# A change to a kernel

A Trainium2 kernel in Tile. Each change is traced through the code before it is run; then its result is given, and at the end why.

## The inputs

From the reference program:

~~~python
D_MODEL = 2048
BATCH = 1
SEQ = 512
DEPTH = 1
CTX_LEN = 256
GRID_W = 64
N_DIR = 2
D_MIX = D_MODEL
SSD_WIDTH = D_MIX // 2
GDN_WIDTH = D_MIX - SSD_WIDTH
SSD_HEAD_DIM = 64
SSD_HEADS = SSD_WIDTH // SSD_HEAD_DIM
SSD_GROUPS = 2
SSD_HEADS_PER_GROUP = SSD_HEADS // SSD_GROUPS
SSD_STATE = 128
SSD_CONV_DIM = SSD_WIDTH + 2 * SSD_GROUPS * SSD_STATE
GDN_HEAD_DIM = 128
GDN_HEADS = GDN_WIDTH // GDN_HEAD_DIM
GDN_CONV_DIM = 3 * GDN_WIDTH
CONV_K = 5
CHUNK = 128
EPS = 1e-6
OFF_XBC = D_MIX
OFF_DT = OFF_XBC + SSD_CONV_DIM
OFF_QKV = OFF_DT + N_DIR * SSD_HEADS
OFF_BETA = OFF_QKV + GDN_CONV_DIM
OFF_ALPHA = OFF_BETA + N_DIR * GDN_HEADS
IN_DIM = OFF_ALPHA + N_DIR * GDN_HEADS
DEPTH_2 = 2
N_MEM = 256
W_MEM = D_MODEL // 4
W_CONV = (D_MODEL - W_MEM) // 2
W_DIFF = D_MODEL - W_MEM - W_CONV
W_MIX = W_CONV + W_DIFF + W_MEM
CONV_GROUP_DIM = 128
CONV_GROUPS = W_CONV // CONV_GROUP_DIM
CONV_WIDTH = 3
DIFF_V_DIM = 128
DIFF_HALF_DIM = 64
MEM_HEAD_DIM = 128
def setup_inputs(seed=0):
    out = dict(first_inputs(seed))
    for name, value in second_inputs(seed + 1).items():
        if name != "x":
            out[name + "_2"] = value
    return out
def setup_inputs(seed=0):
    import zlib
    import numpy as np
    out = dict(_drawn_inputs(seed))
    spreads = {}
    factors = {'c_ctx': 3.634,
     'b_ada': 3.205,
     'conv_ssd_b': 5.177,
     'ssd_d': 3.224,
     'ssd_norm_w': 2.763,
     'gdn_norm_w': 4.775,
     'conv_b_2': 6.095,
     'diff_q_norm_g_2': 7.679,
     'diff_k_norm_g_2': 8.0,
     'lambda_k2_2': 5.373,
     'diff_head_norm_g_2': 7.5,
     'mem_norm_g_2': 8.0,
     'mem_q_norm_g_2': 8.0,
     'mem_k_norm_g_2': 8.0}
    for name, (base, spread) in spreads.items():
        noise = np.random.default_rng([zlib.crc32(name.encode()), seed]).standard_normal(out[name].shape)
        drawn = base * np.exp(spread * noise) if base else spread * noise
        out[name] = jnp.asarray(drawn.astype(out[name].dtype))
    for name, factor in factors.items():
        out[name] = (out[name] * factor).astype(out[name].dtype)
    return out
~~~

## The kernel

This version passes the check below. Parts that the changes do not touch are left out, as marked.

~~~python
import math
from functools import partial
from itertools import chain, zip_longest
from contextlib import ExitStack, contextmanager
import numpy as np
import concourse.bass as bass
import concourse.tile as tile
from concourse import mybir
F32 = mybir.dt.float32
F32R = mybir.dt.float32r
I32 = mybir.dt.int32
AF = mybir.ActivationFunctionType
ALU = mybir.AluOpType
AX = mybir.AxisListType
ADD, SUB, MUL, MAX, MIN = ALU.add, ALU.subtract, ALU.mult, ALU.max, ALU.min
P = 128
D = 2048
KT = 16
SEQ, CTX = 512, 256
EPS = 1e-6
GH = 8
AHEAD = {"ada": 200, "mem": 300, "A": 300, "z": 300, "S": 300, "C": 150, "o1": 300, "tm": 300, "fm": 300, "o2": 300}
ZFILL = {"keys": 2, "keys end": 2, "head": 1, "group": 2, "pair": (2, 2, 2, 4)}
# ... lines 24 to 30 stand in the diff
    m = {"ident": i == j, "LS": -1.0 * (i > j), "US": -1.0 * (i < j), "LI": i >= j, "UI": i <= j}
# ... lines 32 to 43 stand in the diff
    e2[np.arange(48), np.arange(48)] = 1.0
    e2[64 + np.arange(48), np.arange(48)] = 1.0
    sel = (np.arange(P)[:, None] % 32 == np.arange(2)[None, :]).astype(np.float32)
    return np.concatenate([cst, dist, e2, cut, sel], axis=1).astype(np.float32)
COLS = {}
_n = 0
for _name, _w in (
    ("pre", 16), ("post", 16), ("ssdn", 8), ("gdnn", 1), ("c", 16), ("cc", 16), ("bada", 48),
    ("dsk", 8), ("ng", 32), ("mng", 32), ("cw2", 36), ("cb2", 12),
    ("dqg", 2), ("dkg", 2), ("dhg", 2), ("mqg", 2), ("mkg", 2),
    ("csw", 60), ("csb", 12), ("cgw", 120),
):
# ... lines 56 to 58 left out
def lay_out(inp):
    a = {k: np.asarray(v) for k, v in inp.items()}
    def tiles(v):
        return v.reshape(-1, P).T
    def fm(w):
        n = w.shape[1] // P
        return np.ascontiguousarray(w.reshape(2, 8, P, n, P).transpose(3, 0, 2, 1, 4)).reshape(n, 2, P, 1024)
    def tm(w, g):
        n = w.shape[1] // g
        return np.ascontiguousarray(w.reshape(8, 2, P, n, g).transpose(3, 0, 2, 1, 4)).reshape(n, 8, P, 2 * g)
    o = {}
    o["xT"] = np.ascontiguousarray(a["x"][0].T).reshape(KT, P, SEQ)
    o["cT"] = np.ascontiguousarray(a["ctx"][0].T.reshape(8, 2, P, CTX).transpose(0, 2, 1, 3)).reshape(8, P, 512)
    o["mT"] = np.ascontiguousarray(a["mem_2"][0].T.reshape(8, 2, P, 256).transpose(0, 2, 1, 3)).reshape(8, P, 512)
    cw2 = a["conv_w_2"].reshape(2 * 3 * 6, P).T
    dup = lambda v: np.concatenate([v, v], axis=1).T
    cols = [
        tiles(a["pre_norm_w"]), tiles(a["post_norm_w"]), tiles(a["ssd_norm_w"]), tiles(a["gdn_norm_w"]),
        tiles(a["c"]), tiles(a["c_ctx"]), tiles(a["b_ada"]), tiles(np.repeat(a["ssd_d"][0], 64)), tiles(a["norm_g_2"]), tiles(a["mem_norm_g_2"]),
        cw2, tiles(a["conv_b_2"]), dup(a["diff_q_norm_g_2"]), dup(a["diff_k_norm_g_2"]),
        a["diff_head_norm_g_2"].T, a["mem_q_norm_g_2"].T, a["mem_k_norm_g_2"].T,
        tiles(a["conv_ssd_w"]), tiles(a["conv_ssd_b"]), tiles(a["conv_gdn_w"]),
    ]
    o["cols"] = np.ascontiguousarray(np.concatenate(cols, axis=1))
    db, gb = a["ssd_dt_bias"][0], a["gdn_dt_bias"][0]
    da, ga = a["ssd_a_log"][0], a["gdn_a_log"][0]
    o["rowp"] = np.concatenate(
        [db[0], gb[0], db[1], gb[1], da[0], ga[0], da[1], ga[1]]
        + [a[n][l] for l in range(2) for n in ("lambda_q1_2", "lambda_k1_2", "lambda_q2_2", "lambda_k2_2")]
    )[None, :].copy()
    w = a["w_in"][0]
    small = np.concatenate([w[:, 3584:3600], w[:, 6704:6712], w[:, 3600:3616], w[:, 6712:6720], w[:, 6688:6704]], axis=1)
    o["w_small"] = np.ascontiguousarray(small.reshape(2, 8, P, 64).transpose(0, 2, 1, 3)).reshape(2, P, 512)
    o["w_in"] = fm(np.concatenate([w[:, :3584], w[:, 3616:6688]], axis=1))
    o["w_out"] = fm(a["w_out"][0])
    wa = a["w_ada"][0].reshape(KT, P, 6, 1024)
    o["w_ada"] = np.ascontiguousarray(wa.transpose(2, 0, 1, 3))
    for l in range(2):
# ... lines 97 to 99 left out
        o[f"w_fm{l}"] = fm(np.concatenate([w[:, :3072], w[:, 5376:6144], w[:, 6656:]], axis=1))
        o[f"w_mkv{l}"] = tm(a["w_mem_kv_2"][l], 512)
        o[f"w_o{l}"] = fm(a["w_out_2"][l])
    o["cst"] = shape_constants()
    return o
class K:
    def __init__(self, tc, I, out):
        self.tc, self.nc, self.I, self.out = tc, tc.nc, I, out
        self.st, self.ld = tc.nc.scalar, tc.nc.sync
        self.queue = []
        self.part = "A"
# ... lines 111 to 125 left out
    def split(self, hi, lo, src, eng=None):
        nc = self.nc
        nc.scalar.copy(hi, src)
# ... lines 129 to 138 left out
    def proj_fm(self, outs, src, m=P, halves=(0, 1)):
        nc = self.nc
        for half in halves:
            hi, lo = self.wpiece(src[half], 8 * m)
            for ps, xh, xl in outs:
                for k in range(8):
                    kk = 8 * half + k
                    s = slice(k * m, (k + 1) * m)
# ... lines 147 to 149 left out
    def proj_tm(self, pss, src, g, xh, xl):
        nc = self.nc
        for pc in range(8):
            hi, lo = self.wpiece(src[pc], 2 * g)
            for t, ps in enumerate(pss):
                ts = slice(t * P, (t + 1) * P)
                for k in range(2):
                    kk = 2 * pc + k
                    s = slice(k * g, (k + 1) * g)
# ... lines 159 to 161 left out
    def psum(self, tag, name=None):
        return self.pp.tile([P, 512], F32, tag=tag, name=name or tag)
    def big(self, name, dt=F32):
        return self.xy.tile([P, 512], dt, tag="xy", name=name)
    def tmp(self, name, dt=F32):
        return self.wk.tile([P, 512], dt, tag="t", name=name)
    def small(self, shape, name):
        one = name in ("rx", "rt")
        return self.sm.tile(shape, F32, tag=f"{name}{int(np.prod(shape[1:]))}", name=name, bufs=1 if one else 2)
    def transposes(self, ps, src, n=4):
        for m in range(n):
            self.nc.tensor.transpose(ps[:, m * P:(m + 1) * P], src[:, m * P:(m + 1) * P], self.C["ident"])
    def rsqrt_small(self, out, src, scale, n):
        v, sh = self.nc.vector, list(out.shape)
        f = lambda t: t if len(sh) == 2 else t.rearrange("p (a b) -> p a b", a=sh[1])
        m = int(np.prod(sh[1:]))
        x, t = f(self.small([P, m], "rx")), f(self.small([P, m], "rt"))
        e = f(self.sm.tile([P, m], I32, tag=f"i{m}", name="ri", bufs=1))
        v.tensor_scalar(out=x, in0=src, scalar1=scale, scalar2=EPS, op0=MUL, op1=ADD)
# ... lines 181 to 190 left out
    def m4(self, name):
        return self.C[name].rearrange("p (o j) -> p o j", o=1).to_broadcast([P, 4, P])
    def first(self, out, src):
        with self.tc.high_priority(4000):
            self.nc.sync.dma_start(out=out, in_=src)
    def setup(self, ctx):
        nc, tc, I = self.nc, self.tc, self.I
        self.cp = ctx.enter_context(tc.tile_pool(name="cp", bufs=1))
        self.wst = ctx.enter_context(tc.tile_pool(name="wst", bufs=3))
        self.xy = ctx.enter_context(tc.tile_pool(name="xy", bufs=48))
        self.sm = ctx.enter_context(tc.tile_pool(name="sm1", bufs=4))
        self.dr = ctx.enter_context(tc.tile_pool(name="dr", bufs=1, space=bass.MemoryType.DRAM))
        self.cols = self.cp.tile([P, COLS["csw"]], F32, name="cols")
        self.first(self.cols, I["cols"][:, :COLS["csw"]])
        ident = self.cp.tile([P, P], F32, name="ident")
        self.first(ident, I["cst"][:, :P])
# ... lines 207 to 213 stand in the diff
        nc, I = self.nc, self.I
        nm = len(NCONST) * P
        def load(t, src):
            nc.sync.dma_start(out=t, in_=src)
            return t
# ... lines 219 to 227 stand in the diff
        nc.vector.tensor_scalar(out=self.negc, in0=self.negc, scalar1=-1.0, scalar2=None, op0=MUL)
        self.e2 = self.cp1.tile([P, 48], F32R, name="e2")
        nc.vector.tensor_copy(self.e2, load(self.tmp("e2r")[:, :48], I["cst"][:, nm + 896:nm + 944]))
        self.hcw = self.cp1.tile([P, 192], F32, name="hcw")
        cw = load(self.tmp("cw")[:, :192], I["cols"][:, COLS["csw"]:])
        nc.vector.tensor_scalar(out=self.hcw, in0=cw, scalar1=0.5, scalar2=None, op0=MUL)
        self.hcb = self.hcw[:, 60:72]
        lamv = load(self.tmp("lamr"), I["rowp"][:, 96:].to_broadcast([P, 512])).rearrange("p (a b d) -> p a b d", a=4, b=2)
        lm = self.wk.tile([P, 4, 64], F32, tag="t", name="lm")
        nc.vector.tensor_tensor(out=lm, in0=lamv[:, :, 0, :], in1=lamv[:, :, 1, :], op=MUL)
        ls = self.cp1.tile([P, 4], F32, name="ls")
        nc.vector.tensor_reduce(out=ls, in_=lm, axis=AX.X, op=ADD)
        le = self.cp1.tile([P, 4], F32, name="le")
        nc.scalar.activation(out=le, in_=ls, func=AF.Exp)
        self.nlam = self.cp.tile([P, 2], F32, name="nlam")
        self.lam_init = [0.8 - 0.6 * float(np.exp(-0.3 * l)) for l in range(2)]
# ... lines 244 to 249 left out
        ps = self.psum("g", "rsc")
# ... lines 251 to 258 left out
    def rstd_diag(self, sq, n, width, dg, cols=None):
# ... lines 260 to 263 left out
        for c in range(t):
            nc.vector.tensor_scalar(out=dg[:, c * P:(c + 1) * P], in0=self.C["ident"], scalar1=cols[:, c:c + 1], scalar2=None, op0=MUL)
        return dg
    def rstd_rows(self, dg, out):
        nc, n = self.nc, dg.shape[1]
        ps = self.psum("g", "rs")
        nc.tensor.matmul(ps[:, :n], lhsT=self.ones, rhs=dg, start=True, stop=True)
        nc.scalar.copy(out, ps[:, :n])
    def ada_setup(self):
# ... lines 273 to 277 left out
        th = self.cp1.tile([P, 32], F32, name="cth")
# ... lines 279 to 284 left out
        self.mod = self.cp1.tile([P, 32, 2], F32, name="mod")
        self.am = self.cp1.tile([P, KT, 2], F32, name="am")
    def ada_chunk(self, cch):
        nc = self.nc
        pss = [self.psum("ch", "ada") for _ in range(2)]
        for q in range(KT // 4):
            raws = []
            for k in range(4 * q, 4 * q + 4):
                with self.tc.high_priority(AHEAD["ada"]):
                    raw = self.wk.tile([P, 1024], F32, tag="ar", name="ar")
                    nc.sync.dma_start(out=raw, in_=self.I["w_ada"][cch, k])
# ... lines 296 to 307 left out
        for r, ps in zip(rows, pss):
            nc.scalar.copy(r, ps)
        yield
        tp = self.psum("g", "adat")
        for h in range(2):
            for t in range(4):
                c = 2 * (4 * h + t)
                nc.tensor.matmul(tp[:, c:c + 2], lhsT=rows[h][:, t * P:(t + 1) * P], rhs=self.sel32, start=True, stop=True)
        m = self.mod[:, cch * 8:(cch + 1) * 8, :]
        c0 = COLS["bada"] + cch * 8
        b = self.cols[:, c0:c0 + 8].rearrange("p (t o) -> p t o", o=1).to_broadcast([P, 8, 2])
        nc.vector.tensor_tensor(out=m, in0=tp[:, :16].rearrange("p (t s) -> p t s", s=2), in1=b, op=ADD)
    def gate_acc(self, i):
        nc = self.nc
        acc = self.wk.tile([P, 512], F32, tag="gacc", name="gacc")
        for k in range(KT):
            w = self.wk.tile([P, 512], F32, tag="gw", name="gw")
            nc.sync.dma_start(out=w, in_=self.I["w_ada"][4 + i // 2, k][:, (i % 2) * 512:(i % 2 + 1) * 512])
# ... lines 326 to 333 left out
        ps = self.psum("g", "gate")
# ... lines 335 to 339 left out
    def mem_prep(self):
        nc = self.nc
        self.mh, self.ml = [], []
        for t in range(8):
            x = self.tmp("mT")
            with self.tc.high_priority(AHEAD["mem"]):
                nc.sync.dma_start(out=x, in_=self.I["mT"][t])
# ... lines 347 to 359 left out
    def mem_proj(self, l, i, name):
        nc = self.nc
        pss = [self.psum("mm", name) for _ in range(2)]
        for pc in range(8):
            with self.tc.high_priority(AHEAD["mem"]):
# ... lines 365 to 367 left out
                nc.gpsimd.dma_start(out=raw, in_=self.I[f"w_mkv{l}"][i][pc])
                for k in range(2):
                    s, g = slice(k * 512, (k + 1) * 512), self.col("mng", l * 16 + 2 * pc + k)
                    nc.scalar.activation(out=hi[:, s], in_=raw[:, s], func=AF.Copy, scale=g)
                    nc.vector.scalar_tensor_tensor(out=lo[:, s], in0=raw[:, s], scalar=g, in1=hi[:, s].bitcast(F32), op0=MUL, op1=SUB)
            for t, ps in enumerate(pss):
                ts = slice(t * P, (t + 1) * P)
                for k in range(2):
                    kk, s = 2 * pc + k, slice(k * 512, (k + 1) * 512)
# ... lines 377 to 381 left out
    def mem_k(self, l):
# ... lines 383 to 386 left out
        for t in range(2):
            ss = self.small([P, 4], "mkss")
            for h in range(4):
                j = self.junk()
                nc.scalar.activation(out=j, in_=pss[t][:, h * P:(h + 1) * P], func=AF.Square,
                                     scale=self.mr[:, t:t + 1], accum_out=ss[:, h:h + 1])
# ... lines 393 to 396 left out
            nc.vector.tensor_tensor(out=kt.rearrange("p (h j) -> p h j", h=4), in0=pss[t].rearrange("p (h j) -> p h j", h=4),
                                    in1=r.rearrange("p (h o) -> p h o", o=1).to_broadcast([P, 4, P]), op=MUL)
# ... lines 399 to 409 left out
    def mem_v(self, l):
# ... lines 411 to 413 left out
        for t in range(2):
            e = self.tmp("mve")
            nc.scalar.activation(out=e, in_=pss[t], func=AF.Copy, scale=self.mr[:, t:t + 1])
            self.store(mvd[:, t, :], e)
    def junk(self):
        return self.wk.tile([P, P], F32, tag="junk", name="junk", bufs=2)
    def load_x(self):
# ... lines 421 to 423 left out
        for src, n, out, acc in (("cT", 8, self.cts, self.cacc), ("xT", 16, self.xts, self.xacc)):
            for t in range(n):
                big = src == "xT" and t < 15
                m = self.big("xT") if big else self.wk.tile([P, 512], F32, tag="xT2" if src == "xT" else "cT", name=src)
                nc.sync.dma_start(out=m, in_=self.I[src][t])
# ... lines 429 to 484 left out
        for half in range(2):
# ... lines 486 to 499 left out
    def tables(self, ph, ps):
# ... lines 501 to 511 left out
        T = lambda name, w=48: (self.ts if name in ("sp", "ncum", "dtd") else self.tb).tile([P, w, n], F32, tag=f"tab{name}{ph.name}", name=name)
# ... lines 513 to 532 left out
        sp = T("sp")
        nc.vector.scalar_tensor_tensor(out=sp, in0=x1, scalar=0.0, in1=pl, op0=MAX, op1=ADD)
        be = T("be", 16)
        nc.scalar.activation(out=be, in_=v[:, 48:64, :], func=AF.Tanh, scale=0.5)
        nc.vector.tensor_scalar(out=be, in0=be, scalar1=0.5, scalar2=0.5, op0=MUL, op1=ADD)
        G = W("G")
        negc = self.negc.rearrange("p (c o) -> p c o", o=1).to_broadcast([P, 48, n])
# ... lines 540 to 542 left out
        nc.tensor.matmul(cps[:, :24 * n], lhsT=self.C["UI"], rhs=Gf[:, :24 * n], start=True, stop=True)
        nc.tensor.matmul(cps[:, 24 * n:48 * n], lhsT=self.C["LI"], rhs=Gf[:, 24 * n:], start=True, stop=True)
# ... lines 545 to 549 left out
        ncum = T("ncum")
        nc.vector.tensor_scalar(out=ncum, in0=cum, scalar1=-1.0, scalar2=None, op0=MUL)
        dke = T("dke")
        nc.vector.tensor_tensor(out=dke, in0=tv, in1=cum, op=SUB)
        nc.scalar.activation(out=dke, in_=dke, func=AF.Exp)
        dec = T("dec")
# ... lines 556 to 558 left out
        nbe = T("nbe", 16)
# ... lines 560 to 562 left out
        dtd = T("dtd")
# ... lines 564 to 570 left out
        for c in range(n):
            nc.tensor.transpose(rps[:112, c * P:(c + 1) * P], cin[:, c, :], self.C["ident"])
        tok = ph.tok
        rh = self.tmp("rh", F32R)
        nc.scalar.copy(rh[:112, :tok], rps[:112, :tok])
        rows = (self.tb if ph.lat else self.ts).tile([P, tok], F32R, tag="tabrows" + ph.name, name="rows")
        nc.scalar.copy(rows[:64, :], rps[:64, :tok])
# ... lines 578 to 580 left out
    def row_bcast(self, out, ph, c, t0=0, n=None):
        n = n or ph.tok
        self.nc.tensor.matmul(out, lhsT=self.e2[:112, c:c + 1].to_broadcast([112, P]), rhs=ph.rows[:112, t0:t0 + n],
                              start=True, stop=True)
    def unit_rows(self, ph, u, d):
        ps = self.psum("g", "rows")
# ... lines 587 to 593 left out
    def ucol(self, ph, tab, c, u, bcast=True):
# ... lines 595 to 598 left out
        return v.rearrange("p (a o) -> p a o", o=1).to_broadcast([P, 4, P]) if bcast else v
    def conv_silu(self, ps, ph, widx, bidx, nt, out):
# ... lines 601 to 604 left out
        nc.scalar.copy(x, ps)
        bias = self.hcb[:, bidx:bidx + 1] if bidx is not None else 0.0
        nc.scalar.activation(out=acc, in_=ps, func=AF.Identity, scale=w(2), bias=bias)
# ... lines 608 to 617 left out
    def gdn_tile(self, which, h, phs, outs):
        t = which * 8 + h
        tg = self.targets(phs, "qkv")
        self.proj_fm(tg, self.I["w_in"][28 + t])
        for ph, (ps, _, _), out in zip(phs, tg, outs):
            self.conv_silu(ps, ph, 72 + t, None, 24, out)
    def unit_tile(self, name):
        return self.wk.tile([P, 512], F32, tag=f"in{name}", name=name)
# ... lines 626 to 633 left out
    def seg(self, ph, ps, c, u, name, cols=None):
        t = self.tmp(name)
        cols = self.ucol(ph, ph.ncum, c, u, False) if cols is None else cols
        for m in range(4):
            s = slice(m * P, (m + 1) * P)
            self.nc.scalar.activation(out=t[:, s], in_=ps[:, s], func=AF.Identity, bias=cols[:, m:m + 1])
        return t
    def stage_a(self, ph, u, kT):
        nc = self.nc
        v4 = lambda t: t.rearrange("p (m j) -> p m j", m=4)
# ... lines 644 to 646 left out
        for m in range(4):
            nc.scalar.activation(out=self.junk(), in_=tp[:, m * P:(m + 1) * P], func=AF.Square, accum_out=ss[:, m:m + 1])
# ... lines 649 to 651 left out
        nc.vector.tensor_tensor(out=v4(ktm), in0=v4(tp), in1=rk.rearrange("p (a o) -> p a o", o=1).to_broadcast([P, 4, P]), op=MUL)
        self.defer(lambda: self.stage_a2(ph, u, ktm))
    def stage_a2(self, ph, u, ktm):
        nc = self.nc
        v4 = lambda t: t.rearrange("p (m j) -> p m j", m=4)
# ... lines 657 to 659 left out
        nc.scalar.copy(kn, tp2)
# ... lines 661 to 663 left out
        R.A, R.Ad = self.diag_tile(f"A{ph.name}{u}")
# ... lines 665 to 672 left out
        for m in range(4):
            s = slice(m * P, (m + 1) * P)
            nc.tensor.matmul(kk[:, s], lhsT=kn[:, s], rhs=kn[:, s], start=True, stop=True)
        A = self.tmp("A")
        if ph.lat:
            nc.vector.tensor_tensor(out=A, in0=p1, in1=p2, op=MAX)
        else:
            nb = self.ucol(ph, ph.ncum, 40, u, False)
            for m in range(4):
                s = slice(m * P, (m + 1) * P)
                nc.vector.scalar_tensor_tensor(out=A[:, s], in0=rB[:, s], scalar=nb[:, m:m + 1], in1=p1[:, s], op0=ADD, op1=MAX)
        nc.scalar.activation(out=A, in_=A, func=AF.Exp, scale=-1.0)
# ... lines 685 to 689 left out
        nc.vector.tensor_tensor(out=A, in0=kk, in1=A, op=MUL)
        b1, b2 = self.tmp("b1"), self.tmp("b2")
        nc.gpsimd.tensor_tensor(out=v4(b1), in0=self.m4("LS"), in1=self.ucol(ph, ph.be, 0, u), op=MUL)
        nc.gpsimd.tensor_tensor(out=v4(b2), in0=self.m4("US"), in1=self.ucol(ph, ph.be, 8, u), op=MUL)
        nc.gpsimd.tensor_tensor(out=b1, in0=b1, in1=b2, op=ADD)
        nc.vector.tensor_tensor(out=A, in0=A, in1=b1, op=MUL)
        self.store(R.A, A)
        At = self.tmp("At")
        nc.vector.transpose(out=At, in_=A)
        self.store(At_dram, At)
    def diag_tile(self, name):
        t = self.dr.tile([1, 4 * (32 * 512 + 32)], F32, name=name)
        full = t[0, :P * 512].rearrange("(p w) -> p w", w=512)
        blocks = t.rearrange("o (b r) -> (o b) r", b=4)[:, :32 * 512].rearrange("b (i m j) -> b m i j", i=32, m=4)[:, :, :, :32]
        return full, blocks
    def solve(self, units):
        nc = self.nc
        M = self.sol.tile([P, 32, 32], F32, tag="solM", name="solM")
        T = self.sol.tile([P, 256], F32, tag="solT", name="solT")
# ... lines 709 to 715 left out
        for j in range(1, 31):
            r = 31 - j
            t = T[:, :r * j].rearrange("p (r c) -> p r c", c=j)
            nc.vector.tensor_tensor(out=t, in0=M[:, j + 1:, j:j + 1].to_broadcast([P, r, j]),
                                    in1=M[:, j:j + 1, 0:j].to_broadcast([P, r, j]), op=MUL)
# ... lines 721 to 729 left out
    def inverse(self, ph, u):
        nc = self.nc
        v4 = lambda t: t.rearrange("p (m j) -> p m j", m=4)
        R = ph.units[u]
        dx, l0 = R.dx
        xs = []
        for d in range(2):
            x = self.wk.tile([P, P], F32, tag=f"xd{d}", name=f"xd{d}")
            for b in range(4):
                r0 = 64 * d + l0 + 4 * b
                self.ld.dma_start(out=v4(x)[32 * b:32 * b + 32], in_=dx[r0:r0 + 4].rearrange("m (i j) -> i m j", i=32))
            xs.append(x)
        A = self.wk.tile([P, 512], F32, tag="ldA", name="ldA")
        self.ld.dma_start(out=A, in_=R.A)
        xf, xb = xs
        xt = self.wk.tile([P, P], F32, tag="xt", name="xt")
# ... lines 746 to 806 stand in the diff
        v4 = lambda t: t.rearrange("p (m j) -> p m j", m=4)
        R = ph.units[u]
        ms = [slice(m * P, (m + 1) * P) for m in range(4)]
        T = self.inverse(ph, u)
        self.flush()
        kn = self.wk.tile([P, 512], F32, tag="ldkn", name="ldkn")
        self.ld.dma_start(out=kn, in_=R.kn)
        ktm = self.wk.tile([P, 512], F32, tag="ldktm", name="ldktm")
        self.ld.dma_start(out=ktm, in_=R.ktm)
        ke, vb, at, qd = [], [], [], []
        for d in range(2):
            t = self.wk.tile([P, 512], F32, tag="ke", name="ke") if d == 0 else ktm
            nc.gpsimd.tensor_tensor(out=v4(t), in0=v4(ktm), in1=self.ucol(ph, ph.dke, 24 * d + 16, u), op=MUL)
# ... lines 820 to 822 left out
        for d in range(2):
            t = self.wk.tile([P, 512], F32, tag=f"vb{d}", name=f"vb{d}")
            nc.vector.tensor_tensor(out=v4(t), in0=v4(vp), in1=self.ucol(ph, ph.be, 8 * d, u), op=MUL)
            vb.append(t)
        if ph.lat:
# ... lines 828 to 830 left out
            for m in range(4):
                nc.scalar.activation(out=self.junk(), in_=qp[:, ms[m]], func=AF.Square, accum_out=ssq[:, m:m + 1])
# ... lines 833 to 837 left out
            for m in ms:
                nc.tensor.matmul(qk[:, m], lhsT=kn[:, m], rhs=qT[:, m], start=True, stop=True)
            nc.vector.tensor_tensor(out=DT, in0=qk, in1=DT, op=MUL)
            for d, mk in ((0, "UI"), (1, "LI")):
                t = self.wk.tile([P, 512], F32, tag="at", name="at") if d == 0 else DT
                nc.gpsimd.tensor_tensor(out=v4(t), in0=v4(DT), in1=self.m4(mk), op=MUL)
                at.append(t)
                rp = self.unit_rows(ph, u, d)
                e = self.tmp("eR")
                nc.scalar.activation(out=e, in_=rp, func=AF.Exp)
# ... lines 848 to 853 left out
        for i in range(ph.n):
            for hl, h in enumerate(heads):
                steps = []
                for d in range(2):
                    ch = i if d == 0 else ph.n - 1 - i
                    m = ch if ph.lat else 2 * hl + ch
                    steps.append(self.chunk(ph, d, h, ch, ms[m], i, T[d], kn, ke[d], vb[d], at, qd, po if ph.lat else None, done))
# ... lines 861 to 865 left out
        for m in range(4):
            nc.scalar.activation(out=self.junk(), in_=po[:, ms[m]], func=AF.Square, accum_out=sso[:, m:m + 1])
# ... lines 868 to 874 left out
        nc.vector.tensor_tensor(out=v4(o), in0=v4(po), in1=f.rearrange("p (a o) -> p a o", o=1).to_broadcast([P, 4, P]), op=MUL)
        self.defer(lambda: self.stage_c2(u, o))
    def stage_c2(self, u, o):
# ... lines 878 to 881 left out
        nc.scalar.activation(out=oT, in_=op, func=AF.Copy, scale=self.col("gdnn"))
        self.store(self.yd[8 + u], oT)
    def chunk(self, ph, d, h, ch, m, i, T, kn, ke, vb, at, qd, o, done):
        nc = self.nc
        if i == 0 and not ph.lat:
            self.S[d][h] = self.wk.tile([P, P], F32, tag="S", name="S")
        S = self.S[d][h]
        ps = self.psum("ch", f"ch")
        first = i == 0 and not ph.lat
        c = 24 * d + 16 + h
        if first:
            r = vb[:, m]
        else:
            nc.tensor.matmul(ps[:, 0:P], lhsT=kn[:, m], rhs=S, start=True, stop=True)
# ... lines 896 to 898 left out
        nc.tensor.matmul(ps[:, P:2 * P], lhsT=T[:, m], rhs=r, start=True, stop=True)
        vn = self.wk.tile([P, P], F32, tag=f"vn", name="vn")
        nc.scalar.copy(vn, ps[:, P:2 * P])
        if ph.lat:
            if not done:
                done.append(nc.tensor.matmul(o[:, m], lhsT=qd[d][:, m], rhs=S, start=True, stop=False).ins)
            else:
                with self.tc.issue_after(done[0]):
                    nc.tensor.matmul(o[:, m], lhsT=qd[d][:, m], rhs=S, start=False, stop=False)
        yield
        last = ph.lat and i == ph.n - 1
        if not last:
            nc.tensor.matmul(ps[:, 2 * P:3 * P], lhsT=ke[:, m], rhs=vn, start=True, stop=True)
            if first:
                nc.vector.tensor_copy(S, ps[:, 2 * P:3 * P])
            else:
                nc.vector.scalar_tensor_tensor(out=S, in0=S, scalar=ph.dec[:, c, ch:ch + 1], in1=ps[:, 2 * P:3 * P], op0=MUL, op1=ADD)
        if ph.lat:
            nc.tensor.matmul(o[:, m], lhsT=at[d][:, m], rhs=vn, start=False, stop=last and d == 1)
    def ssd_tile(self, t, phs, outs):
        tg = self.targets(phs, "xbc")
        self.proj_fm(tg, self.I["w_in"][16 + t])
        for ph, (ps, _, _), out in zip(phs, tg, outs):
            self.conv_silu(ps, ph, t, t, 12, out)
    def ssd_states(self, g, btm, xtm, hp):
# ... lines 924 to 926 left out
        for ph in (self.pc, self.pl):
            n = ph.n
            for i in range(n - 1 if ph.lat else n):
                for d in range(2):
                    ch = i if d == 0 else n - 1 - i
                    c0 = 24 * d + 8 * g
                    b8 = lambda tab: tab[:, c0:c0 + 8, ch:ch + 1].to_broadcast([P, 8, 64])
# ... lines 934 to 938 left out
                    if h[d] is None:
                        nc.scalar.copy(new, st)
# ... lines 941 to 948 left out
    def ssd_group(self, g):
        nc, wk = self.nc, self.wk
        pl, both = self.pl, (self.pl, self.pc)
        v4 = lambda t: t.rearrange("p (m j) -> p m j", m=4)
# ... lines 953 to 958 left out
        for ph in both:
# ... lines 960 to 962 left out
            nc.scalar.copy(b, tp[:, :ph.tok])
        cb = wk.tile([P, 512], F32, tag="cb", name="cb")
        def products():
            cbp = self.psum("g", "cbp")
            for c in range(4):
                s = slice(c * P, (c + 1) * P)
                nc.tensor.matmul(cbp[:, s], lhsT=bT["l"][:, s], rhs=cT[:, s], start=True, stop=True)
            nc.scalar.copy(cb, cbp)
        def x_tokens(t, xT):
            for ph in both:
                tp = self.psum("g", "xtp")
                self.transposes(tp, xT[ph.name], ph.n)
                nc.scalar.copy(xtm[ph.name][:, :, t * P:(t + 1) * P], tp[:, :ph.tok].rearrange("p (c j) -> p c j", c=ph.n))
# ... lines 976 to 989 left out
        for pr in range(4):
            yd = self.psum("ch", "yd")
            for e in range(2):
# ... lines 993 to 999 left out
                for m in range(4):
                    s = slice(m * P, (m + 1) * P)
# ... lines 1002 to 1005 left out
                nc.gpsimd.tensor_tensor(out=v4(b1), in0=self.m4("LI"), in1=self.scol(pl.sp, 24 + hc), op=MUL)
                for m in range(4):
                    s = slice(m * P, (m + 1) * P)
                    nc.vector.scalar_tensor_tensor(out=b1[:, s], in0=self.C["UI"], scalar=pl.sp[:, hc, m:m + 1],
# ... lines 1010 to 1019 left out
            for d in range(2):
# ... lines 1021 to 1025 left out
                rp = self.psum("g", "rp2")
                c0 = 24 * d + 8 * g + 2 * pr
                sel = self.wk.tile([112, 2, 64], F32R, tag="sel", name="sel")
                nc.vector.tensor_copy(sel, self.e2[:112, c0:c0 + 2].bitcast(F32).rearrange("p (a o) -> p a o", o=1).to_broadcast([112, 2, 64]))
                nc.tensor.matmul(rp, lhsT=sel.rearrange("p a j -> p (a j)"), rhs=pl.rows[:112, :], start=True, stop=True)
                eR = self.tmp("eR")
                nc.scalar.activation(out=eR, in_=rp, func=AF.Exp)
# ... lines 1033 to 1043 left out
    def ssd_rstd(self, g):
        sq = self.zp.tile([P, 512], F32, tag="t", name="sqr")
        self.ld.dma_start(out=sq, in_=self.rbd[g])
        dg = self.rstd_diag(sq, 512, 512, self.zp.tile([P, 512], F32, tag="t", name="rdiag"))
        def rest():
            rb = self.zp.tile([P, 512], F32, tag="t", name="rb")
# ... lines 1050 to 1052 left out
    def scol(self, tab, c):
        return tab[:, c, :].rearrange("p (a o) -> p a o", o=1).to_broadcast([P, 4, P])
    def z_tile(self, t):
        nc = self.nc
        tg = self.targets((self.pl,), "z")
        ps = tg[0][0]
        for half in range(2):
            part, self.part = self.part, "z"
            self.proj_fm(tg, self.I["w_in"][t], halves=(half,))
            self.part = part
            if half:
                th = self.zp.tile([P, 512], F32, tag="t", name="zth")
                nc.scalar.activation(out=th, in_=ps, func=AF.Tanh, scale=0.5)
# ... lines 1066 to 1068 left out
    def work(self, name, bufs):
        @contextmanager
        def scope():
            with self.tc.tile_pool(name=name, bufs=1) as p:
                old, self.wk = getattr(self, "wk", None), Work(p, bufs)
                yield
                self.wk = old
        return scope()
# ... lines 1077 to 1079 left out
    def block1(self):
# ... lines 1081 to 1085 left out
        with ExitStack() as st:
            self.cp1 = st.enter_context(tc.tile_pool(name="cp1", bufs=1))
            dram = lambda n, sh: self.dr.tile(sh, F32, name=n)
            self.zd, self.yd, self.rbd = dram("zd", [16, P, 512]), dram("yd", [16, P, 512]), dram("rbd", [2, P, 512])
            self.S = [[None] * GH for _ in range(2)]
# ... lines 1091 to 1098 left out
            with self.work("wk0", {"t": 3, "acc": 3, "rx": 1, "rc": 1, "ar": 9, "cT": 8, "xT2": 1}):
# ... lines 1100 to 1111 left out
            self.tb = st.enter_context(tc.tile_pool(name="tb", bufs=1))
            self.zp = Work(st.enter_context(tc.tile_pool(name="zp", bufs=1)), {"t": 3, "junk": 1})
            self.rest = chain(*(self.z_tile(t) for t in range(16)))
            sol = st.enter_context(ExitStack())
            self.sol = Work(sol.enter_context(tc.tile_pool(name="sol", bufs=1)), {})
            self.ts = sol.enter_context(tc.tile_pool(name="ts", bufs=1))
            with self.work("wkA", {"t": 10, "inkT": 2, "inkTc": 1, "junk": 2}):
                with self.work("wkT", {"t": 4, "s": 9}):
# ... lines 1120 to 1130 left out
                    if p == 2:
                        self.solve(pl.units[0:4])
                self.fill(ZFILL["keys end"])
                self.flush()
            self.solve(pc.units)
            self.part = "S"
            with self.work("wkS", {"t": 5, "hp": 9, "sel": 1, "bt": 2}):
                self.ssd_group(0)
                self.solve(pl.units[4:8])
                self.fill(ZFILL["group"])
                self.ssd_group(1)
                self.flush()
# ... lines 1143 to 1149 stand in the diff
                    for j in range(2):
                        u = 2 * p + j
                        qT = self.unit_tile("qT")
                        self.gdn_tile(0, u, (pl,), (qT,))
                        self.stage_c(pl, u, ls[j], qT)
                        if p == 3 and j == 0:
                            old, self.wk = self.wk, self.zp
                            self.yh, self.yl = self.y1(range(8))
                            self.wk = old
                    if p == 0:
                        self.ssd_rstd(1)
                    self.fill(ZFILL["pair"][p])
# ... lines 1162 to 1172 left out
    def sq_add(self, acc, src, first, eng=None):
        nc = self.nc
        if first:
# ... lines 1176 to 1208 left out
    def merge1(self):
        nc = self.nc
        self.part = "o1"
        with self.work("wkO", {"t": 5, "junk": 2, "acc": 2, "sql": 2, "rO": 1, "gacc": 4, "gw": 4}):
            ahead = [self.psum("mm", "o1") for _ in range(3)]
            for m, ps in enumerate(ahead):
                self.proj_fm([(ps, self.yh, self.yl)], self.I["w_out"][m], halves=(0,))
# ... lines 1216 to 1220 left out
            for m in range(16):
                ps = ahead[m] if m < 3 else self.psum("mm", "o1")
                self.proj_fm([(ps, yh, yl)], self.I["w_out"][m], halves=(1,) if m < 3 else (0, 1))
# ... lines 1224 to 1237 left out
            for k in range(16):
                xr = self.wk.tile([P, 512], F32, tag="xr", name="xr", bufs=4)
                nc.sync.dma_start(out=xr, in_=self.I["xT"][k])
# ... lines 1241 to 1245 left out
    def next_x(self, l, k, x, acc):
# ... lines 1247 to 1250 left out
        nc.scalar.activation(out=h, in_=x, func=AF.Copy, scale=g)
# ... lines 1252 to 1263 left out
    def head_norm(self, pss, nseg, w, out):
# ... lines 1265 to 1268 left out
        for t in range(4):
            nc.scalar.activation(out=out[t], in_=pss[t], func=AF.Copy, scale=self.rc2[:, t:t + 1])
            j = self.wk.tile([P, 512], F32, tag="t", name="hj")[:, :n]
            nc.scalar.activation(out=j, in_=out[t], func=AF.Square)
            nc.vector.tensor_reduce(out=ss[:, t * nseg:(t + 1) * nseg], in_=v(j), axis=AX.X, op=ADD)
        r = self.small([P, 4 * nseg], "hr")
        self.rsqrt_small(r, ss, 1.0 / w, 4 * nseg)
        for t in range(4):
            rb = r[:, t * nseg:(t + 1) * nseg].rearrange("p (s o) -> p s o", o=1).to_broadcast([P, nseg, w])
            nc.vector.tensor_tensor(out=v(out[t]), in0=v(out[t]), in1=rb, op=MUL)
    def qk_group(self, l, src, gain, name):
# ... lines 1280 to 1285 left out
        for h in range(3):
            ps = self.psum("g", "qkT")
            for t in range(4):
                nc.tensor.transpose(ps[:, t * P:(t + 1) * P], tmt[:, t, h * P:(h + 1) * P], self.C["ident"])
# ... lines 1290 to 1294 left out
            for c in range(2):
                r, o, lo = slice(64 * c, 64 * c + 64), slice(64 - 64 * c, 128 - 64 * c), los[c]
                if gain is None:
                    nc.scalar.copy(st[c][r], ps[r])
                    nc.vector.tensor_tensor(out=lo[r], in0=ps[r], in1=st[c][r].bitcast(F32), op=SUB)
                    nc.gpsimd.dma_start(out=st[c][o], in_=lo[r])
                else:
                    nc.scalar.activation(out=st[c][r], in_=ps[r], func=AF.Copy, scale=gain[r])
# ... lines 1303 to 1307 left out
    def v_group(self, src):
        pss = self.tm_group(src, 384)
        v = self.wk.tile([P, 4, 384], F32, tag="vtm", name="vtm")
        for t in range(4):
            self.nc.scalar.activation(out=v[:, t, :], in_=pss[t], func=AF.Copy, scale=self.rc2[:, t:t + 1])
        return v
    def keys_first(self, pt, n):
# ... lines 1315 to 1317 left out
        self.nc.scalar.copy(e[:, :n * P], tp[:, :n * P])
# ... lines 1319 to 1324 left out
    def diff_head(self, l, h, q, k, v, hl):
# ... lines 1326 to 1328 left out
        nm = len(NCONST) * P
        nc.sync.dma_start(out=bias, in_=self.I["cst"][:, nm:nm + 896])
# ... lines 1331 to 1333 left out
        for qc in range(4):
            qs = slice(qc * P, (qc + 1) * P)
            ps_ = []
            mx, s = self.small([P, 2], "mx"), self.small([P, 2], "ps")
            for c in range(2):
# ... lines 1339 to 1344 left out
                nc.vector.tensor_tensor_reduce(out=p, in0=sc, in1=bias[:, b0:b0 + 512], scale=1.0, scalar=-3.0e38,
# ... lines 1346 to 1361 left out
    def diff_out(self, p, r, v, hl, o, ss, qc):
        nc, qs = self.nc, slice(qc * P, (qc + 1) * P)
# ... lines 1364 to 1369 left out
    def diff_end(self, l, o, ss, y):
# ... lines 1371 to 1374 left out
        v4 = o.rearrange("p (m j) -> p m j", m=4)
# ... lines 1376 to 1396 left out
                nc.tensor.transpose(ps[:, t * P:(t + 1) * P], tmt[t][:, hs], self.C["ident"])
# ... lines 1398 to 1428 left out
        ps = self.psum("mm", "fm")
        e = self.wk.tile([P, 512], F32, tag="fe", name="fe")
        for half in range(2):
# ... lines 1432 to 1507 left out
    def tile(self, shape, dt, tag, name):
        return self.pool.tile(shape, dt, tag=tag, name=name, bufs=self.bufs[tag])
# ... lines 1510 to 1512 left out
    def tile(self, shape, dt, tag, name, bufs=None):
        return self.pool.tile(shape, dt, tag=tag, name=name, bufs=self.b.get(tag, bufs or 1))
# ... lines 1515 to 1527 left out
def kernel(**inputs):
# ... lines 1529 to 1532 left out
    I = {n: nc.dram_tensor(n, a.shape, mybir.dt.from_np(a.dtype), kind="ExternalInput").ap() for n, a in arrays.items()}
# ... lines 1534 to 1538 left out
~~~

## The check

Each version is built for the chip and then run in the instruction-level simulator with its race detector on. The run must end, and the outputs must be finite and agree with the reference within bounds. A version can fail by a data race, a semaphore race, a deadlock, NaN or inf, wrong values, a read of memory that it has not written, or a refusal by the build. The simulator fills memory that was never written with NaN and refuses most reads of bytes that still belong to an earlier tile. Tile gives a tile its slot at its first write; tiles of one tag take their slots in the order in which the code first writes them, while other ready work may be reordered; a deadlock over slots is found when the kernel is built.

## Change 1, to the kernel above

~~~diff
--- before.py
+++ after.py
@@ -24,7 +24,8 @@
 FFILL = {"q": 2, "k": 2, "queries": 1, "mem q": 2, "mem queries": 1}
 CONST_STEP, MEM_STEP, LOAD_STEP = 8, 3, 4
 MEM_LOADS = 9
-NCONST = ["ident", "LS", "US", "LI", "UI", "C32", "C64", "H32", "P32", "H64"]
+NCONST = ["ident", "LS", "US", "LI", "UI"]
+NCUT = 32 + 32 + 64 + 64 + 2
 def shape_constants():
     i = np.arange(P)[:, None]
     j = np.arange(P)[None, :]
@@ -32,12 +33,10 @@
     fold = lambda a, s: a.reshape(P, P // s, s).any(axis=1)
     for s in (32, 64):
         bi, bj = i // s, j // s
-        m[f"C{s}"] = (bi // 2 == bj // 2) & (bi != bj)
         dia = bi == bj
         m[f"H{s}"] = dia & np.where(bi % 2 == 0, i >= j, i <= j)
         m[f"Y{s}"] = (dia & np.where(bi % 2 == 1, i >= j, i <= j)).T
-    m["P32"] = i // 32 == (j // 32 ^ 1)
-    cut = np.concatenate([fold(m["H32"], 32), fold(m["Y32"], 32), fold(m["Y64"], 64), 1 - i // 32 % 2, i // 32 % 2], axis=1)
+    cut = np.concatenate([fold(m["H32"], 32), fold(m["Y32"], 32), fold(m["H64"], 64), fold(m["Y64"], 64), 1 - i // 32 % 2, i // 32 % 2], axis=1)
     cst = np.concatenate([m[n].astype(np.float32) for n in NCONST], axis=1)
     dist = np.abs(np.arange(P)[:, None] - (np.arange(896)[None, :] - 384)).astype(np.float32)
     e2 = np.zeros((P, 48), np.float32)
@@ -207,7 +206,7 @@
         self.C = {"ident": ident}
         nm = len(NCONST) * P
         self.sel32 = self.cp.tile([P, 2], F32, name="sel32")
-        self.first(self.sel32, I["cst"][:, nm + 1074:nm + 1076])
+        self.first(self.sel32, I["cst"][:, nm + 944 + NCUT:nm + 946 + NCUT])
         self.ones = self.cp.tile([P, P], F32, name="ones")
         nc.vector.memset(self.ones, 1.0)
     def constants(self):
@@ -219,9 +218,9 @@
         cst = load(self.cp1.tile([P, nm - P], F32, name="cst"), I["cst"][:, P:nm])
         for i, n in enumerate(NCONST[1:]):
             self.C[n] = cst[:, i * P:(i + 1) * P]
-        cut = load(self.cp1.tile([P, 130], F32, name="cut"), I["cst"][:, nm + 944:nm + 1074])
-        self.cut = {"H32": cut[:, 0:32], "Y32": cut[:, 32:64], "Y64": cut[:, 64:128]}
-        self.even32, self.odd32 = cut[:, 128:129], cut[:, 129:130]
+        cut = load(self.cp1.tile([P, NCUT], F32, name="cut"), I["cst"][:, nm + 944:nm + 944 + NCUT])
+        self.cut = {"H32": cut[:, 0:32], "Y32": cut[:, 32:64], "H64": cut[:, 64:128], "Y64": cut[:, 128:192]}
+        self.even32, self.odd32 = cut[:, 192:193], cut[:, 193:194]
         self.rowp = load(self.cp1.tile([P, 96], F32, name="rowp"), I["rowp"][:, :96].to_broadcast([P, 96]))
         self.negc = self.cp1.tile([P, 48], F32, name="negc")
         nc.scalar.activation(out=self.negc, in_=self.rowp[:, 48:96], func=AF.Exp)
@@ -746,61 +745,52 @@
         nc.vector.transpose(out=xt, in_=xb)
         nc.vector.tensor_tensor(out=xf, in0=xf, in1=xt, op=ADD)
         nc.vector.transpose(out=xb, in_=xf)
-        ms = [slice(m * P, (m + 1) * P) for m in range(4)]
         tag = lambda n, w: self.wk.tile([P, w], F32, tag=n, name=n)
         cut = lambda t, w: t.rearrange("p (m j) -> p m j", j=w)
-        full = lambda t, w: t.rearrange("p (m o j) -> p m o j", o=1, j=w).to_broadcast([P, 4, P // w, w])
-        wide = lambda t, w: t.rearrange("p (m b j) -> p m b j", m=4, j=w)
         rep = lambda t: t.rearrange("p (o j) -> p o j", o=1).to_broadcast([P, 4, t.shape[1]])
-        mask = lambda n, w: self.C[n].rearrange("p (o b j) -> p o b j", o=1, j=w).to_broadcast([P, 4, P // w, w])
         half = lambda t, h: t.rearrange("p (m b j) -> p m b j", m=4, j=32)[:, :, h, :]
+        def blocks(out, lhsT, rhs, w, other):
+            for m in range(4):
+                c = slice(m * w, (m + 1) * w)
+                for b in range(P // w):
+                    r, o = slice((b ^ other) * w, (b ^ other) * w + w), slice(b * w, (b + 1) * w)
+                    l = lhsT[r, c] if lhsT.shape[1] < 512 else lhsT[r, m * P + b * w:m * P + b * w + w]
+                    nc.tensor.matmul(out[o, c], lhsT=l, rhs=rhs[r, c], start=True, stop=True)
         N, Nt = tag("N", 256), tag("Nt", 256)
         for t, x in ((N, xf), (Nt, xb)):
             for h, e in enumerate((self.even32, self.odd32)):
-                nc.gpsimd.tensor_scalar(out=half(t, h), in0=cut(x, 32), scalar1=e, scalar2=None, op0=MUL)
-        Cs, H = self.tmp("Cs"), self.tmp("H")
-        nc.gpsimd.tensor_tensor(out=v4(Cs), in0=v4(A), in1=self.m4("C32"), op=MUL)
-        nc.gpsimd.tensor_tensor(out=wide(H, 32), in0=full(xf, 32), in1=mask("H32", 32), op=MUL)
+                nc.scalar.activation(out=half(t, h), in_=cut(x, 32), func=AF.Copy, scale=e)
         hy, Rc = tag("w", 256), tag("Rc", P)
         Hc, Yc = hy[:, 0:P], hy[:, P:]
         nc.vector.tensor_tensor(out=cut(Yc, 32), in0=cut(xb, 32), in1=rep(self.cut["Y32"]), op=MUL)
         nc.vector.tensor_tensor(out=cut(Hc, 32), in0=cut(xf, 32), in1=rep(self.cut["H32"]), op=MUL)
         ps = self.psum("g", "inv32")
         rp, zp, ztp = ps[:, 0:P], ps[:, P:2 * P], ps[:, 2 * P:3 * P]
-        for m in range(4):
-            c = slice(m * 32, (m + 1) * 32)
-            nc.tensor.matmul(rp[:, c], lhsT=Cs[:, ms[m]], rhs=Yc[:, c], start=True, stop=True)
-        Rf = self.tmp("Rf")
+        blocks(rp, A, Yc, 32, 1)
         nc.scalar.copy(Rc, rp)
-        nc.vector.tensor_tensor(out=wide(Rf, 32), in0=full(rp, 32), in1=mask("P32", 32), op=MUL)
-        for m in range(4):
-            c = slice(m * 32, (m + 1) * 32)
-            nc.tensor.matmul(zp[:, c], lhsT=Rf[:, ms[m]], rhs=Hc[:, c], start=True, stop=True)
-        for m in range(4):
-            c = slice(m * 32, (m + 1) * 32)
-            nc.tensor.matmul(ztp[:, c], lhsT=H[:, ms[m]], rhs=Rc[:, c], start=True, stop=True)
-        for t, z in ((N, zp), (Nt, ztp)):
+        blocks(ztp, Hc, Rc, 32, 0)
+        blocks(zp, Rc, Hc, 32, 1)
+        for t, z in ((Nt, ztp), (N, zp)):
             for h, e in enumerate((self.odd32, self.even32)):
                 nc.vector.scalar_tensor_tensor(out=half(t, h), in0=cut(z, 32), scalar=e, in1=half(t, h), op0=MUL, op1=ADD)
-        Cs, H = self.tmp("Cs"), self.tmp("H")
-        nc.gpsimd.tensor_tensor(out=v4(Cs), in0=v4(A), in1=self.m4("C64"), op=MUL)
-        nc.vector.tensor_tensor(out=wide(H, 64), in0=full(N, 64), in1=mask("H64", 64), op=MUL)
-        Yc, Rc = tag("w", 256), tag("w", 256)
+        Yc, Hc, Rc = tag("w", 256), tag("w", 256), tag("w", 256)
         nc.vector.tensor_tensor(out=cut(Yc, 64), in0=cut(Nt, 64), in1=rep(self.cut["Y64"]), op=MUL)
+        nc.vector.tensor_tensor(out=cut(Hc, 64), in0=cut(N, 64), in1=rep(self.cut["H64"]), op=MUL)
         ps = self.psum("g", "inv64")
         rp, ztp = ps[:, 0:256], ps[:, 256:512]
-        for m in range(4):
-            c = slice(m * 64, (m + 1) * 64)
-            nc.tensor.matmul(rp[:, c], lhsT=Cs[:, ms[m]], rhs=Yc[:, c], start=True, stop=True)
+        blocks(rp, A, Yc, 64, 1)
         nc.scalar.copy(Rc, rp)
-        tf, tb = [self.wk.tile([P, 512], F32, tag=n, name=n) for n in ("tf", "tb")]
-        nc.gpsimd.tensor_tensor(out=wide(tf, 64), in0=full(Nt, 64), in1=mask("UI", 64), op=MUL)
-        nc.gpsimd.tensor_tensor(out=wide(tb, 64), in0=full(Nt, 64), in1=mask("LI", 64), op=MUL)
-        for m in range(4):
-            c = slice(m * 64, (m + 1) * 64)
-            nc.tensor.matmul(ztp[:, c], lhsT=H[:, ms[m]], rhs=Rc[:, c], start=True, stop=True)
-        nc.scalar.copy(wide(tf, 64)[:64, :, 1, :], cut(ztp, 64)[:64])
-        nc.scalar.copy(wide(tb, 64)[64:, :, 0, :], cut(ztp, 64)[64:])
+        tf, tb = self.T[0]
+        self.T.reverse()
+        wide = lambda t: t.rearrange("p (m b j) -> p m b j", m=4, j=64)
+        for t, mask in ((tf, "UI"), (tb, "LI")):
+            for b in range(2):
+                r = slice(64 * b, 64 * b + 64)
+                k = self.C[mask][r, 64 * b:64 * b + 64].rearrange("p (o j) -> p o j", o=1).to_broadcast([64, 4, 64])
+                nc.gpsimd.tensor_tensor(out=wide(t)[r, :, b, :], in0=cut(Nt, 64)[r], in1=k, op=MUL)
+        blocks(ztp, Hc, Rc, 64, 0)
+        nc.scalar.copy(wide(tf)[:64, :, 1, :], cut(ztp, 64)[:64])
+        nc.scalar.copy(wide(tb)[64:, :, 0, :], cut(ztp, 64)[64:])
         return tf, tb
     def stage_c(self, ph, u, vT, qT=None):
         nc = self.nc
@@ -1143,7 +1133,12 @@
             sol.close()
             two = {n: 2 for n in ("inqT", "invT", "ldkn")}
             self.part = "C"
-            with self.work("wkC", {"t": 5, "junk": 1, "r": 3, "vn": 3, "S": 8, "w": 2, **two}):
+            with self.work("wkC", {"t": 5, "junk": 1, "r": 3, "vn": 3, "S": 8, "w": 3, **two}):
+                self.T = [[self.wk.tile([P, 512], F32, tag=f"T{n}{i}", name=f"T{n}") for n in "fb"] for i in range(2)]
+                for f, b in self.T:
+                    w = lambda t: t.rearrange("p (m b j) -> p m b j", m=4, j=64)
+                    nc.gpsimd.memset(w(f)[64:, :, 0, :], 0.0)
+                    nc.gpsimd.memset(w(b)[:64, :, 1, :], 0.0)
                 for p in range(4):
                     c, ls = self.pair_tiles(2, p, "vT")
                     self.stage_c(pc, p, c)
~~~

### Trace

1. The diff, hunk by hunk.
- Constants: `NCONST` drops five masks; `NCUT` = 194; `cut` gains `fold(m["H64"], 64)`.
- `setup`: the `sel32` source becomes `nm + 944 + NCUT`.
- `constants`: the `cut` tile is `[P, NCUT]`; a slice of H64 is added, and those of Y64, `even32`, `odd32` move.
- `inverse`: masked full matmuls become `blocks`, 32x32 and 64x64 matmuls on partition slices into PSUM tiles `inv32`, `inv64` (tag "g"). N and Nt are filled by ScalarE. Tag "w" gets four tiles a call. `tf`, `tb` come from `self.T`.
- `block1`: "w" gets 3 slots; four persistent T tiles, one quarter of each memset.

2. Do the constant offsets agree? `nm` = 5 x 128 = 640. Layout: cst 640, dist 896, e2 48, cut 32+32+64+64+2 = 194, sel 2. `cut` starts at nm+944 and `sel` at nm+944+194. Slices 0:32, 32:64, 64:128, 128:192, 192, 193 follow the concatenation order. `m["H64"]` is still built in the loop. The printed users of `self.C` name only ident, LS, US, LI, UI, all kept.

3. Is the new activation legal? `func=AF.Copy, scale=e` with an fp32 `[P,1]` SBUF scale. The Trainium skill, ScalarE: Activation LUTs, allows scale as a per-partition pointer operand. Shapes: `half(t, h)` is [P,4,32], `cut(x, 32)` is [P,4,32]. Both halves of N and Nt are written before the `scalar_tensor_tensor` reads them.

4. Is the arithmetic of the first `blocks` call kept? Old: `rp[:, c] = Cs[:, ms[m]].T @ Yc[:, c]`, with Cs keeping blocks (bi, bj) where bj = bi ^ 1. Output block b equals A[rows b^1, columns block b].T @ Yc[rows b^1, c]. New: `r` = block b^1, `o` = block b, `lhsT[r, m * P + b * w: ...]` since A has 512 columns. The same product.

5. The other calls. `ztp`: H was block diagonal with diagonal block Hc[rows b, c], so output block b is Hc[b, c].T @ Rc[b, c]; `blocks(ztp, Hc, Rc, 32, 0)` has r = o and takes `lhsT[r, c]`, because 128 < 512. `zp`: Rf block (bi, bi^1) was rp[rows bi, c], so output b is Rc[b^1, c].T @ Hc[b^1, c], which `other=1` gives. At w = 64, Hc has 256 columns, c = m*64.., again `lhsT[r, c]`. The values agree with the old code, provided the writes land.

6. Do the `start=True` flags spoil each other? Every matmul has `start=True, stop=True` and its own partitions and columns. Clearing written-bits leaves data, and nothing accumulates, so each result overwrites only its own region. All four b cover partitions 0 to 127 for each c, so `nc.scalar.copy(Rc, rp)` reads written bytes.

7. Tile positions of the 32-wide matmuls. The row tile is the start partition of `lhsT`/`rhs`, the column tile that of the output. Starts are 0, 32, 64, 96, which the Trainium skill, TensorE: Matmul & The Clock Gate, lists as allowed, with both inputs starting at the same `r`. Running `blocks(rp, A, Yc, 32, 1)` for m = 0:
- b=0: rows 32:64, output 0:32, columns 0:32.
- b=1: rows 0:32, output 32:64.
- b=2: rows 96:128, output 64:96.
- b=3: rows 64:96, output 96:128.
For m = 3 the same pattern holds at columns 96:128. All sixteen write one tile `ps = self.psum("g", "inv32")`, [P,512] fp32, 2 KiB per partition: one bank.

8. Are writes from different row tiles into one bank ordered? Tile gives two TensorE instructions queue order only, and that order is not sufficient across row tiles; each row tile needs its own PSUM tile. The Trainium skill, PSUM — Partial Sum Buffer, quotes the vendor guide that different row tiles may not access one bank at the same time and that software must synchronise them. The sixteen matmuls have no data dependence on each other and no wait between them. Consecutive ones, b=0 and b=1, use row tiles 32 and 0 into the same bank. Counted per bank, that is already an unordered pair.

9. Does it survive the finer reading, bank x quadrant? The same page reports the collision for different row tiles into one bank and quadrant. Within one `blocks` call quadrant b is always fed from row tile b ^ other, so a single call has no such pair. The two calls `blocks(ztp, Hc, Rc, 32, 0)` and `blocks(zp, Rc, Hc, 32, 1)` are adjacent on TensorE. Quadrant 0 is written by row tile 0 (ztp, columns 256:384) and then by row tile 32 (zp, columns 128:256). The last ztp matmul (m=3, b=3) is row tile 96 into quadrant 3; the fourth zp matmul (m=0, b=3) is row tile 64 into quadrant 3. Both calls wait only on `nc.scalar.copy(Rc, rp)` and the writer of Hc, which precede the first of them. No printed line puts a wait between ztp and zp. In-order start and end of matmuls does not exclude overlap, since tiled matmuls run concurrently. The vector reads of ztp share the bank and are written after both calls, so they do not separate them. The pair is unordered under either reading.

10. The 64-wide level. `rp` (row tile b^1) and `ztp` (row tile b) are separated through `nc.scalar.copy(Rc, rp)`. Inside a call, row tiles 64 and 0 alternate into the one bank of `inv64`, in different quadrants: a conflict per bank, none per quadrant.

11. Tag "w", 3 slots. First writes: hy, Yc, Hc, Rc. Rc, the fourth, needs hy released; hy's last readers are the 32-level matmuls, which do not depend on the 64-level Rc. The next call's hy needs Yc released, after `blocks(rp, A, Yc, 64, 1)`. No cycle forms.

12. The T tiles. `wide(tf)`: [:64, block 0] and [64:, block 1] by GpSimd, [:64, block 1] by the copy, [64:, block 0] by the memset. The old code gave zero there through UI. For tb the memset covers [:64, block 1], where LI is zero, and the copy covers [64:, block 0]. Nothing printed overwrites the zero quarters. `self.T.reverse()` alternates the pairs; rewriting a pair waits for its earlier matmul readers through Tile's tracking. The GpSimd inputs `cut(Nt, 64)[r]` and `self.C[mask][r, ...]` start at the same partition.

13. Space per partition. `cst` falls from 9 to 4 masks, -2560 bytes; `cut` +256; "w" +1024; T 8192 against 4096 for tf and tb, +4096. Net +2816 bytes during wkC. The other pool sizes are left out, so the total cannot be formed.

14. Weighing. Offsets, values, slot counts and first writes close. A build refusal for space stays undecided by the printed lines and would come first if it occurred. The fault shown is at the first `inverse` call: matmuls of different row tiles write the one bank of `inv32` with nothing between them, on every schedule, and the ztp/zp pair shares quadrants as well. The forecast is a PSUM bank conflict reported as a data race.

Verdict before the run: it fails with a data race (chance of passing: 14 in 100).

### Result

The version failed with a data race.

~~~text
PsumBankConflict: PSUM bank conflict (core 0): PE WRITE(inv32_7798) and the earlier PE WRITE(inv32_7798) both use PSUM bank 4, partitions 0-31, and nothing orders them: the earlier instruction is PE instruction #3679 and engine PE is only synchronized with PE instructions through #3657. PSUM collision: two Tensor Engine matmuls from different row tiles (stationary operands at SBUF partitions 0 and 32, tiling mode 32x32) write the same PSUM bank quadrant (partitions 0-31 and 0-31) without ordering. The PE array runs different row tiles of one tiling mode concurrently; on trn2 this is NRT error 1004 (PSUM_COLLISION) at 4 or more fp32 columns per matmul and silently wrong sums at 1-2 columns.
Prior Instruction I-7828 :  PE Matmult out=[dt.float32@inv32_7798_set+352:[[512, 32], [1, 32]]] in=[dt.float32@Rc_7795_set+96:[[128, 32], [1, 32]], dt.float32@w_7794_set+96:[[256, 32], [1, 32]]] start_tensor_calc=True stop_tensor_calc=True tile_size=(32, 32) tile_position=(0, 0) 
Current Instruction I-7832 :  PE Matmult out=[dt.float32@inv32_7798_set+128:[[512, 32], [1, 32]]] in=[dt.float32@w_7794_set+8192:[[256, 32], [1, 32]], dt.float32@Rc_7795_set+4096:[[128, 32], [1, 32]]] start_tensor_calc=True stop_tensor_calc=True tile_size=(32, 32) tile_position=(32, 0) 
~~~

## Trying a fix

Step 9 found it. I-7828 writes offset 352 = 256 + 96: `ztp`, m=3, b=0, row tile 0. I-7832 writes offset 128: `zp`, m=0, b=0, row tile 32. Synchronization reaches only #3657, before #3679. A wait between the calls is needed; moving the `ztp` reads there supplies it.

~~~diff
--- before.py
+++ after.py
@@ -769,7 +769,6 @@
         blocks(rp, A, Yc, 32, 1)
         nc.scalar.copy(Rc, rp)
-        blocks(ztp, Hc, Rc, 32, 0)
-        blocks(zp, Rc, Hc, 32, 1)
-        for t, z in ((Nt, ztp), (N, zp)):
+        for t, z, lhsT, rhs, other in ((Nt, ztp, Hc, Rc, 0), (N, zp, Rc, Hc, 1)):
+            blocks(z, lhsT, rhs, 32, other)
             for h, e in enumerate((self.odd32, self.even32)):
                 nc.vector.scalar_tensor_tensor(out=half(t, h), in0=cut(z, 32), scalar=e, in1=half(t, h), op0=MUL, op1=ADD)
~~~

The vector reads of `ztp` now come before `zp` in the code. Tile serializes two engines on one bank, so TensorE waits for VectorE, which waited for `ztp`. No tile or slot is added. At both levels `rp` and `ztp` are already separated by the copy into `Rc`. The risk is that column-level tracking leaves the calls unordered, or that a later fault was hidden; both weigh little. Chance of passing: 84 in 100.

The patched version passed the check.

The pass confirms that the `ztp` reads, moved ahead of `zp`, put a wait between the two calls; this cures the fault, though the patched version was not run on a chip. It keeps the rest of the change. "A wait between the calls is needed" is too strong: a separate PSUM tile for one of the products would also keep the two writes apart. The check reports no other fault.

## Why change 1 failed

The deciding rule, from the PSUM page that step 8 names: different row tiles of one tiling mode must not write one bank and quadrant unordered. That page measured error 1004 at 4 or more fp32 columns; these matmuls write 32, so on a chip the run can end with that error. Before the change, `zp` and `ztp` already shared the bank, but every matmul read `lhsT` over all 128 partitions, a single row tile.

The trace in hindsight. Step 9 decided it, with the pair that the message reports. Steps 8 and 14 go too far for this check: step 8 says that each row tile needs its own PSUM tile, and step 14 counts any unordered row tiles in the one bank as the fault. The patched version still lets single `blocks` calls alternate row tiles across different quadrants of one bank, and it passes.

The PSUM page quotes the vendor rule per bank but reports its measured collision per bank and quadrant; the pattern left in the patched version was not run on a chip.

Step 13 rested on left-out pool sizes; the run started, so space sufficed. The pass bears out the conclusions of steps 4, 5, 11 and 12 in the simulator.

To carry over. Where matmuls read partition slices, list the row tiles that feed each PSUM bank and quadrant. Any two writes from different row tiles of one tiling mode into the same bank and quadrant need a wait or an explicit drain between them, the wait for example through another engine's read, or one of them can go to its own PSUM tile.
